# A change to a kernel

A Trainium2 kernel in raw Bass. Each change is traced through the code before it is run; then its result is given, and at the end why.

## The inputs

From the reference program:

~~~python
D_MODEL = 1024
BATCH = 1
SEQ = 256
DEPTH = 1
N_HEADS = 8
N_KV = 2
HEAD_DIM = 64
HPG = N_HEADS // N_KV
NSA_WIDTH = N_HEADS * HEAD_DIM
KV_WIDTH = N_KV * HEAD_DIM
ROPE_DIM = HEAD_DIM // 4
ROPE_THETA = 500000.0
CMP_BLOCK = 32
CMP_STRIDE = 16
SLC_BLOCK = 64
N_SLC = 16
WINDOW = 512
Q_BLOCK = 128
PHI_HIDDEN = 256
N_BRANCH = 3
LRU_WIDTH = D_MODEL
LRU_BLOCKS = 8
LRU_BD = LRU_WIDTH // LRU_BLOCKS
LRU_C = 8.0
CONV_W = 4
D_FF = 4 * D_MODEL
EPS = 1e-6
NEG = -1e30
FORCE_SCORE = 1e4
COL_WIDTHS = (NSA_WIDTH,) + (KV_WIDTH,) * 6 + (N_BRANCH * N_HEADS, LRU_WIDTH, LRU_WIDTH, 2 * D_MODEL)
IN_COLS = sum(COL_WIDTHS)
DEPTH_2 = 2
D_FF_2 = 2816
D_MIX = D_MODEL
N_KV_HEADS = 2
GROUP = N_HEADS // N_KV_HEADS
ATTN_W = N_HEADS * HEAD_DIM
KV_W = N_KV_HEADS * HEAD_DIM
CONV_CH = D_MIX - ATTN_W
CONV_WIDTH = 31
WINDOW_2 = 128
BLOCK = 128
ROT_DIM = HEAD_DIM // 4
PLE_DIM = 256
IN_W = ATTN_W + 2 * KV_W + 2 * CONV_CH
_drawn_inputs = setup_inputs
def setup_inputs(seed=0):
    out = dict(first_inputs(seed))
    for name, value in second_inputs(seed + 1).items():
        if name != "x":
            out[name + "_2"] = value
    return out
def setup_inputs(seed=0):
    import zlib
    import numpy as np
    out = dict(_drawn_inputs(seed))
    spreads = {}
    factors = {'norm1_w': 6.987,
     'q_norm_w': 8.0,
     'k_norm_w': 8.0,
     'phi_k_pos': 8.0,
     'phi_v_pos': 64.0,
     'conv_b': 3.979,
     'lru_ba': 22.187,
     'lru_bx': 8.0,
     'norm2_w': 3.159,
     'ffn1_norm_2': 8.0,
     'mix_norm_2': 3.561,
     'sinks_2': 44.008,
     'conv_ln_g_2': 37.936,
     'conv_ln_b_2': 43.544,
     'attn_out_norm_2': 46.048,
     'conv_out_norm_2': 48.432,
     'ffn2_norm_2': 8.0,
     'ple_norm_2': 59.728,
     'final_norm_2': 8.677,
     'conv_b_2': 8.0}
    for name, (base, spread) in spreads.items():
        noise = np.random.default_rng([zlib.crc32(name.encode()), seed]).standard_normal(out[name].shape)
        drawn = base * np.exp(spread * noise) if base else spread * noise
        out[name] = __import__('jax').numpy.asarray(drawn.astype(out[name].dtype))
    for name, factor in factors.items():
        out[name] = (out[name] * factor).astype(out[name].dtype)
    return out
~~~

## The kernel

This version passes the check below. Parts that the changes do not touch are left out, as marked.

~~~python
from contextlib import ExitStack
import numpy as np
import concourse.bass as bass
from concourse import mybir
F32 = mybir.dt.float32
F32R = mybir.dt.float32r
I32 = mybir.dt.int32
ALU = mybir.AluOpType
ACT = mybir.ActivationFunctionType
AX_X = mybir.AxisListType.X
P = 128
S = 256
TT = S // P
D = 1024
KD = D // P
# ... lines 16 to 18 left out
NEG = -1e30
HEADS, HD, KV = 8, 64, 2
PAIRS = HEADS // 2
ROT = HD // 4
HALF = ROT // 2
THETA = 500000.0
CMP_BLOCK, CMP_STRIDE = 32, 16
NCMP = (S - CMP_BLOCK) // CMP_STRIDE + 1
ROWS_C = KV * NCMP
KPHI = CMP_BLOCK * HD // P
PHI = 256
TAPS1 = 4
FF1 = 4096
KF1 = FF1 // P
OFF_KV, OFF_KW, OFF_XR, OFF_YR, OFF_GM = 512, 1024, 1304, 2328, 3352
W_KW = OFF_XR - OFF_KW
LAYERS = 2
FF2 = 2816
KF2 = FF2 // P
TAPS2 = 31
CONV = 512
KC = CONV // P
QUAD = P // KC
PHI_PART = P // QUAD
# ... lines 43 to 48 stand in the diff
KPLE = PLE // P
HALFW = COLS // 2
UPS = FF2 // HALFW
STAGE, SPLIT = 8, 4
SBUF_FIRST, LINE = 16512, 512
V1 = dict(norm1=0, norm2=8, conv_w=16, conv_b=48, ba=56, bx=64, lam=72, pos_k=80, pos_v=96)
NV1 = 112
V2 = dict(ffn1=0, mix=8, ffn2=16, attn=24, conv=28, conv_b=32, ln_g=36, ln_b=40)
NV2 = 44
STATS = dict(rstd=0, attn=TT, ple=2 * TT, e=4 * TT, half=5 * TT, q=7 * TT, conv=8 * TT, warm=9 * TT, last=11 * TT, ffn=14 * TT, norm=15 * TT)
C_STATS = 16 * TT
C_ID, C_EPS, C_M1, C_M2, C_ROPE, C_ROPEC, C_CMASK, C_ROWOK, C_INV, C_SEL, C_SELM, C_FOLD, C_END = np.cumsum(
    [0, P, 1, S, S, TT * 2 * ROT, 2 * ROT, TT * NCMP, TT, HALF, HEADS * NCMP, HEADS, QUAD]).tolist()
C_EARLY = C_M1
class Count:
    def __init__(self, const, terms=()):
        self.const, self.terms = const, [t for t in terms if t[0] is not None and t[1]]
    def __add__(self, n):
        return Count(self.const + n, self.terms)
    def slot(self, n):
        assert all(c % n == 0 for _, c in self.terms)
        return self.const % n
    def lap(self, n):
        assert all(c % n == 0 for _, c in self.terms)
        return Count(self.const // n, [(r, c // n) for r, c in self.terms])
    def value(self, times=1):
        v = self.const * times
        for r, c in self.terms:
            v = r * (c * times) + v
        return v
def wait(eng, sem, count, times=1):
    v = count.value(times)
    if not isinstance(v, int) or v > 0:
        eng.wait_ge(sem, v)
# ... lines 83 to 149 left out
    def link(self, ins):
        self.after(self.note(ins))
# ... lines 152 to 181 left out
def build(nc, a, consts, out, layers=LAYERS):
    ctx = ExitStack()
    with ctx:
# ... lines 185 to 201 left out
        taps2 = sb("taps2", [P, LAYERS, 2 * KC * TAP_PAIRS])
        taps_late = sb("taps_late", [P, LAYERS, LATE * KC])
# ... lines 204 to 215 left out
        x_hi = sb("x_hi", [P, KD, S], F32R)
        x_lo = sb("x_lo", [P, KD, S], F32R)
        h = sb("h", [P, TT, D])
        xs = sb("xs", [P, TT, D])
        rawt = xs[0:TAPS2 * KC, 1, 0:LAYERS * P].rearrange("p (l n) -> p l n", l=LAYERS)
        ang = xs[:, 0, 0:3 * TT * HALF].rearrange("p (i t f) -> p i t f", i=3, t=TT)
        x_rt, th, raw1, raw2, gate, x2, diag = overlay(
# ... lines 223 to 225 left out
            [("diag", [P, 2 * KC, PAIRS_PE, QUAD])])
# ... lines 227 to 272 left out
        y = sb("y", [P, KC, S], stack=mix2)
# ... lines 274 to 278 left out
        ysq = sm2[:, 0, :].rearrange("p (n s) -> p n s", n=KC)
# ... lines 280 to 295 left out
        u_t = sb("u_t", [P, 2 * KC, TAPS2 - 1 + S], stack=lay)
# ... lines 297 to 310 left out
        turns = ctx.enter_context(nc.psum_tensor("turns", [P, 2, 512], F32))
        turn = [turns[:, i, :] for i in range(2)]
# ... lines 313 to 388 left out
        s_in_place = sem("s_in_place")
        s_group_sum = sem("s_group_sum")
        s_norm_cols = sem("s_norm_cols")
        s_shifted = sem("s_shifted")
# ... lines 393 to 431 left out
        def evacuated(eng, name, layer=None):
            n = CHUNKS.at(name, 0, layer)
            wait(eng, acc_free[n.slot(2)], n.lap(2) + 1)
        def turn_read(eng, name, k, layer=None):
            n = TURNS.at(name, k, layer)
            wait(eng, turn_free[n.slot(2)], n.lap(2) + 1)
        def wide_sides(name, i, layer=None):
            d = CHUNKS.at(name, 0, layer).slot(2)
            return (acc[d], pair) if i % 2 == 0 else (acc[1 - d], turns)
        def wide_done(eng, name, i, layer=None, step=None):
# ... lines 442 to 446 left out
        def turns_read(eng, name, count, layer=None):
            for k in range(max(0, count - 2), count):
                turn_read(eng, name, k, layer)
        def shifted_pairs(half, blocks, bank):
            for c in blocks:
                for k in range(2):
                    for i in range(2):
                        quad, at = 2 * k + i, TAPS2 - 1 - i
                        yield (u_t[quad * QUAD:(quad + 1) * QUAD, half * KC + c, at:at + S],
                               bank[c * QUAD:(c + 1) * QUAD, k * S:(k + 1) * S])
# ... lines 457 to 591 left out
        def _(act):
            def split(name, layer=None, step=None, per_step=0, k=0, units=None):
                for i in units if units is not None else range(N_UNITS[name]):
                    n = UNITS.at(name, i + k, layer, step, per_step)
                    wait(act, landed[n.slot(STAGE)], n.lap(STAGE) + 1, 16)
                    if n.const >= SPLIT:
                        wait(act, unit_used, n + (1 - SPLIT))
                    t, w = tiles_of(name), width(name)
                    act.activation(w_hi[:, n.slot(SPLIT), 0:t, 0:w], stage[:, n.slot(STAGE), 0:t, 0:w],
                                   ACT.Copy).then_inc(hi_done, 1)
# ... lines 602 to 647 left out
            def turned_hi(dst, name, k, gain=None, layer=None, step=None, per_step=0, at=None):
                n = TURNS.at(name, k, layer, step, per_step)
                wait(act, turn_done, n + 1)
                bank = turn[n.slot(2)][:, :].rearrange("p (k s) -> p k s", k=2)
# ... lines 652 to 658 left out
            def turned_copy(dst, name, k, layer=None):
                n = TURNS.at(name, k, layer)
                wait(act, turn_done, n + 1)
                act.activation(dst, turn[n.slot(2)][:, :].rearrange("p (k s) -> p k s", k=2),
# ... lines 663 to 673 left out
            def joint_exps_t(name, m, s, probs, layer=None):
                for i in range(2):
                    n = TURNS.at(f"{name}{m}t", i, layer)
                    wait(act, turn_done, n + 1)
                    act.activation(probs[:, s, i * COLS:(i + 1) * COLS], turn[n.slot(2)][:, :],
# ... lines 679 to 695 left out
            for i in range(U):
                turned_hi(x_hi, "norm1", i, gain)
# ... lines 698 to 725 left out
            for k in range(2):
                n = TURNS.at("z", k)
                wait(act, turn_done, n + 1)
                bank = turn[n.slot(2)][:, :].rearrange("p (k s) -> p k s", k=2)
# ... lines 730 to 738 left out
            def lru_gate(which, k):
# ... lines 740 to 742 left out
                for m in range(2):
                    f = 2 * k + m
                    ins = act.activation(dst[:, f, :], turn[n.slot(2)][:, m * S:(m + 1) * S], ACT.Sigmoid,
# ... lines 746 to 810 left out
            act.activation(ghid_t[:, :, :],
                           turn[n.slot(2)][:, 0:4 * QUAD].rearrange("p (k s) -> p k s", k=4)[:, :, 0:ROWS_C],
# ... lines 813 to 850 left out
            act.activation(pc_t[:, :], turn[n.slot(2)][0:HEADS * NCMP, 0:S], ACT.Copy).then_inc(turn_free[n.slot(2)], 1)
# ... lines 852 to 889 left out
            for k in range(2):
                turned_hi(x_hi, "merged", k)
            split("nsa1")
            split("o0", units=range(3))
            for k in range(2, 4):
                turned_hi(x_hi, "merged", k)
# ... lines 896 to 938 left out
            def swiglu(f, after, layer, ahead=0):
# ... lines 940 to 953 left out
                act.activation(r_cols[:, :], turn[n.slot(2)][:, 0:S], ACT.Copy).then_inc(turn_free[n.slot(2)], 1)
# ... lines 955 to 976 left out
            def mix_boundary():
                rms_boundary("La_dn1", "Lmix", x_hi, vec2[:, layer, V2["mix"]:V2["mix"] + KD], "Lq", "La_dn", layer)
            def raw_boundary():
                split("Lb_dn1", layer, units=range(6))
                for k in (0, 1):
                    turned_hi(x_hi, "Lraw", k, None, layer)
                split("Lb_dn1", layer, units=range(6, N_UNITS["Lb_dn1"]))
                split("Lgate0", layer, units=range(3))
                for k in (2, 3):
                    turned_hi(x_hi, "Lraw", k, None, layer)
# ... lines 987 to 990 left out
            def embedding_squares(c):
                evacuated(act, f"Lple{c}", layer)
                for t in range(TT):
                    act.activation(hid2[:, t, :, :].rearrange("p t n -> p (t n)"), e_ple[:, t, c * COLS:(c + 1) * COLS],
                                   ACT.Square, scale=1.0 / D ** 0.5,
                                   accum_out=stat[:, STATS["ple"] + c * TT + t:STATS["ple"] + c * TT + t + 1]).then_inc(s_ple, 1)
            def warm(i):
                return stat[:, STATS["warm"] + i:STATS["warm"] + i + 1]
            for layer in range(layers):
# ... lines 1000 to 1024 left out
                split("Lca", layer, units=range(1, 2))
                joint_exps_t("Latt", 0, 0, pt2, layer)
                joint_exps("Latt", 1, 1, sm2, negm2, dsum2, layer, esink2)
                n = TURNS.at("Latt0v", 0, layer)
                wait(act, turn_done, n + 1)
                act.activation(mixt2[:, :, 0:P], turn[n.slot(2)][:, :].rearrange("p (n q) -> p n q", q=P),
                               ACT.Copy).then_inc(turn_free[n.slot(2)], 1)
                split("Lca", layer, units=range(2, 3))
                joint_exps_t("Latt", 1, 1, pt2, layer)
                joint_exps("Latt", 2, 0, sm2, negm2, dsum2, layer, esink2)
                n = TURNS.at("Latt1v", 0, layer)
                wait(act, turn_done, n + 1)
                act.activation(mixt2[:, 0:2, P:S], turn[n.slot(2)][:, 0:2 * P].rearrange("p (n q) -> p n q", q=P),
                               ACT.Copy).then_inc(turn_free[n.slot(2)], 1)
                split("Lca", layer, units=range(3, U))
                split("Lple0", layer)
                joint_exps_t("Latt", 2, 0, pt2, layer)
                b = chunk_done("Lcg", layer)
                rows_scaled(lambda t: sig[:, t, :], lambda t: acc[b][:, t, :], ACT.Sigmoid).then_inc(acc_free[b], 1)
                split("Lple1", layer)
                split("Lout_a0", layer, units=[0])
                act.wait_ge(s_zero, 3)
                for k in range(2):
                    if k == 1:
# ... lines 1049 to 1055 stand in the diff
                act.activation(att_sq, mixt2[:, :, :].rearrange("p n q -> p (n q)"), ACT.Square).then_inc(s_sqattn, 1)
                for k in range(2):
                    for p in (2 * k, 2 * k + 1):
                        at = V2["attn"] + p
                        ins = act.activation(x_hi[:, p, :], mixt2[:, p, :], ACT.Copy, scale=vec2[:, layer, at:at + 1])
                    ins.then_inc(s_mixhi, 1)
# ... lines 1062 to 1068 stand in the diff
                    act.activation(ysq[:, pair_of, :], y[:, pair_of, :], ACT.Square).then_inc(s_ysq, 1)
                rows = stat[:, STATS["attn"]:STATS["attn"] + TT]
# ... lines 1071 to 1076 stand in the diff
                wait(act, score_done, SCORES.at("Lsum", 2, layer))
                act.activation(stat[:, STATS["norm"]:STATS["norm"] + TT], score[:, 0:TT], ACT.Sqrt,
                               bias=eps).then_inc(score_free, 1)
                act.activation(warm(2), eps, ACT.Silu)
                split("Lout_c0", layer, units=[1])
                def silu_rows(n):
                    wait(act, s_yn, Count(n // 2 + 1, [(layer, 2)]))
                    act.activation(y[:, n, :], y[:, n, :], ACT.Silu, scale=vec2[:, layer, V2["ln_g"] + n:V2["ln_g"] + n + 1],
                                   bias=vec2[:, layer, V2["ln_b"] + n:V2["ln_b"] + n + 1]).then_inc(s_silu, 1)
                def rows_hi(n):
                    wait(act, s_silu, Count(n + 1, [(layer, KC)]))
# ... lines 1088 to 1095 stand in the diff
                rows_hi(2)
                group_squares(0, s_silu, Count(2, [(layer, KC)]))
                rows_hi(3)
                group_squares(1, s_silu, Count(4, [(layer, KC)]))
                split("Lout_c1", layer, units=[0])
                act.activation(warm(3), eps, ACT.Sqrt)
                wait(act, score_done, SCORES.at("Lsum", 4, layer))
                act.activation(stat[:, STATS["conv"]:STATS["conv"] + TT], score[:, 0:TT], ACT.Sqrt,
                               bias=eps).then_inc(score_free, 1)
                split("Lout_c1", layer, units=[1])
                embedding_squares(1)
                rms_boundary("Lout_c1", "Lb_norm", x2_hi, vec2[:, layer, V2["ffn2"]:V2["ffn2"] + KD], "Lb_up0", "Lout_c", layer, 2)
                root(stat[:, STATS["e"]:STATS["e"] + TT], "Lple", bias=eps, layer=layer)
                swiglu("b", raw_boundary, layer)
                split("Lgate1", layer, units=range(3))
                act.activation(warm(0), eps, ACT.Sigmoid)
                if layer + 1 == layers:
                    split("Lgate1", layer, units=[3])
                b = chunk_done("Lgate0", layer)
                act.activation(sig[:, :, :], acc[b][:, :, :], ACT.Sigmoid).then_inc(s_sigs, 1)
                if layer + 1 < layers:
                    split("Lgate1", layer, units=[3])
                if layer + 1 < layers:
                    split("La_up0", layer + 1, units=[0])
# ... lines 1120 to 1154 left out
        def _(dve):
            chain = Chain(dve, dve_chain)
            link, note, after = chain.link, chain.note, chain.after
            def split(name, layer=None, step=None, per_step=0, k=0, units=None):
                for i in units if units is not None else range(N_UNITS[name]):
                    n = UNITS.at(name, i + k, layer, step, per_step)
                    wait(dve, hi_done, n + 1)
                    t, w = tiles_of(name), width(name)
                    dve.tensor_tensor(w_lo[:, n.slot(SPLIT), 0:t, 0:w], stage[:, n.slot(STAGE), 0:t, 0:w],
                                      w_hi[:, n.slot(SPLIT), 0:t, 0:w].bitcast(F32), ALU.subtract).then_inc(lo_done, 1)
# ... lines 1165 to 1196 left out
            def turned_lo(hi, lo, name, k, gain=None, layer=None, step=None, per_step=0, at=None):
                n = TURNS.at(name, k, layer, step, per_step)
                wait(dve, turn_hi, HI_TURNS.at(name, k + 1, layer, step, per_step))
                bank = turn[n.slot(2)][:, :].rearrange("p (k s) -> p k s", k=2)
# ... lines 1201 to 1213 left out
            def add_residual(name, c, scale, layer=None):
# ... lines 1215 to 1224 left out
                dve.sem_inc(s_h, 1)
            def rotate(x, table, tmp, x1_x2, between=lambda i: None):
# ... lines 1227 to 1229 left out
                between(0)
# ... lines 1231 to 1233 left out
                between(1)
# ... lines 1235 to 1237 left out
            def rotate_heads(first, end, table, qk=qk, ropet=ropet, between=lambda i: None):
# ... lines 1239 to 1241 left out
                return rotate(x, part, [ropet[:, :, first:end, 0:HALF], ropet[:, :, first:end, HALF:ROT]],
                              (x[:, :, :, 0:HALF], x[:, :, :, HALF:ROT]), between)
            def joint_maxima(name, m, s, exps, mask, neg, layer=None, of_sink=None, halfway=lambda: None):
# ... lines 1245 to 1261 left out
                if of_sink is None:
                    dve.sem_inc(s_negm, 1)
# ... lines 1264 to 1287 left out
            def mixed_in(name, m, mixed, layer=None):
                n = TURNS.at(f"{name}{m}v", 0, layer)
                wait(dve, turn_done, n + 1)
                if m == 0:
                    dst, src = mixed[:, :, 0:P], turn[n.slot(2)][:, :].rearrange("p (n q) -> p n q", q=P)
                else:
                    dst = mixed[:, 2 * (m - 1):2 * m, P:S]
                    src = turn[n.slot(2)][:, 0:2 * P].rearrange("p (n q) -> p n q", q=P)
# ... lines 1296 to 1300 left out
            def vector_in(k, plan, done, free, bank, dst, cols):
# ... lines 1302 to 1304 left out
                dve.sem_inc(s_vec, 1)
# ... lines 1306 to 1315 left out
            for i in range(U):
                turned_lo(x_hi, x_lo, "norm1", i, gain)
# ... lines 1318 to 1391 left out
            def lru_out(k):
# ... lines 1393 to 1396 left out
                dve.tensor_tensor(xk, turn[n.slot(2)][:, :].rearrange("p (k s) -> p k s", k=2), xk,
# ... lines 1398 to 1443 left out
            rotate_heads(0, 12, ct[:, C_ROPE:C_ROPE + TT * 2 * ROT].rearrange("p (t r) -> p t r", t=TT),
                         between=beside_rotation).then_inc(s_qk, 1)
# ... lines 1446 to 1463 left out
            dve.tensor_copy(kvc[:, :, :], turn[n.slot(2)][0:ROWS_C, 0:2 * HD].rearrange("p (i d) -> p i d", i=2)).then_inc(
# ... lines 1465 to 1475 left out
            dve.tensor_tensor(vb[:, :, :], turn[n.slot(2)][0:HEADS * NCMP, 0:HD].unsqueeze(1).to_broadcast([HEADS * NCMP, HEADS, HD]),
# ... lines 1477 to 1489 left out
            def compressed_keys():
# ... lines 1491 to 1493 left out
                for i in range(2):
                    ins = dve.tensor_copy(kb[i * HD:(i + 1) * HD, :, i, :],
                                          turn[n.slot(2)][i * HD:(i + 1) * HD, 0:ROWS_C].rearrange("p (g n) -> p g n", g=KV))
# ... lines 1497 to 1503 left out
            bank = turn[n.slot(2)]
# ... lines 1505 to 1547 left out
            for k in range(2):
# ... lines 1549 to 1551 left out
                dve.tensor_tensor(dst, dst, turn[n.slot(2)][:, :].rearrange("p (n q) -> p n q", q=S),
# ... lines 1553 to 1581 left out
            dve.sem_inc(s_mixo, 1)
# ... lines 1583 to 1603 left out
            for k in range(2):
                turned_lo(x_hi, x_lo, "merged", k)
# ... lines 1606 to 1609 left out
            for k in range(2, 4):
                turned_lo(x_hi, x_lo, "merged", k)
# ... lines 1612 to 1654 left out
            taps_to = taps2[:, :, :].rearrange("p l (h c j) -> p l h c j", h=2, c=KC)
            for c in range(KC):
                for quad in range(KC):
# ... lines 1658 to 1661 left out
            dve.tensor_copy(taps_late[:, :, :], by_row[:, :, 2 * PAIRS_PE * KC:TAPS2 * KC]).then_inc(score_free, 1)
            link(dve.tensor_reduce(quad_ident, ident.rearrange("p (q m) -> p m q", q=KC), AX_X, ALU.add))
# ... lines 1664 to 1684 left out
            def swiglu(f, layer, between=lambda i: None, ahead=0):
# ... lines 1686 to 1727 left out
                dve.sem_inc(acc_free[CHUNKS.at(f"L{f}_up0", 0, layer).slot(2)], 1)
                after(half_r)
                for i in range(U, N_UNITS[f"L{f}_dn0"]):
# ... lines 1731 to 1733 left out
                    between(i)
# ... lines 1735 to 1743 left out
            dve.sem_inc(acc_free[b], 1)
            for layer in range(layers):
# ... lines 1746 to 1751 left out
                def diagonals(i):
                    if i == U:
                        wait(dve, unit_used, UNITS.at(f"La_up{UPS - 1}", U, layer))
                    if i in (U, U + 3):
                        for n in range(KC) if i == U else range(KC, 2 * KC):
# ... lines 1757 to 1763 left out
                rms_boundary(["La_dn0", "La_dn1"], "Lmix", x_hi, x_lo, vec2[:, layer, V2["mix"]:V2["mix"] + KD], "Lq", layer, "ffn")
# ... lines 1765 to 1780 left out
                dve.wait_ge(s_neg_sinks, layer + 1)
                joint_maxima("Latt", 0, 0, sm2, 1, negm2, layer, esink2)
                split("Lca", layer, units=range(1))
                joint_weights("Latt", 0, 0, sm2, dsum2, coef2, None, layer, esink2)
                split("Lca", layer, units=range(1, 2))
                joint_maxima("Latt", 1, 1, sm2, 1, negm2, layer, esink2)
                joint_weights("Latt", 1, 1, sm2, dsum2, coef2, None, layer, esink2)
                split("Lca", layer, units=range(2, 3))
                joint_maxima("Latt", 2, 0, sm2, 1, negm2, layer, esink2)
                joint_weights("Latt", 2, 0, sm2, dsum2, coef2, None, layer, esink2)
                split("Lca", layer, units=range(3, U))
                split("Lple0", layer)
                evacuated(dve, "Lcg", layer)
                for t in range(TT):
                    ins = dve.tensor_scalar(sig[:, t, :], sig[:, t, :], stat[:, t:t + 1], None, ALU.mult)
                link(ins)
                b = chunk_done("Lca", layer)
                dve.tensor_tensor(u[:, :, :], acc[b][:, :, :], sig[:, :, :], ALU.mult).then_inc(acc_free[b], 1)
                split("Lple1", layer)
                mixed_in("Latt", 2, mixt2, layer)
                for m in (1, 2):
                    turn_read(dve, f"Latt{m}v", 0, layer)
                dve.sem_inc(s_mixo, 1)
                dve.wait_ge(s_zero, 3)
# ... lines 1805 to 1815 stand in the diff
                        for k in range(2):
                            f = 2 * k + half
                            at = (LATE - 1 - back) * KC + f
                            w, rows = taps_late[:, layer, at:at + 1], bank[:, k * S:(k + 1) * S - back]
                            if back == 0:
                                bias = vec2[:, layer, V2["conv_b"] + f:V2["conv_b"] + f + 1]
                                ins = dve.tensor_scalar(y_late[:, f, :], rows, w, bias, ALU.mult, ALU.add)
                            else:
                                ins = dve.scalar_tensor_tensor(y_late[:, f, back:S], rows, w, y_late[:, f, back:S],
                                                               ALU.mult, ALU.add)
                        if back < LATE - 1:
# ... lines 1827 to 1832 stand in the diff
                    late_taps(half)
                split("Lout_a0", layer)
                for k in range(2):
                    wait(dve, s_mixhi, Count(k + 1, [(layer, 2)]))
                    for p in (2 * k, 2 * k + 1):
                        at = V2["attn"] + p
                        ins = dve.scalar_tensor_tensor(x_lo[:, p, :], mixt2[:, p, :], vec2[:, layer, at:at + 1],
                                                       x_hi[:, p, :].bitcast(F32), ALU.mult, ALU.subtract)
                    ins.then_inc(s_mixlo, 1)
                split("Lout_a1", layer, units=range(1))
                wait(dve, s_conv, Count(1, [(layer, 1)]))
                for k in range(2):
                    of = slice(2 * k, 2 * k + 2)
                    dve.tensor_tensor(y[:, of, :], pair[:, k, :].rearrange("p (n s) -> p n s", s=S), y_late[:, of, :],
                                      ALU.add).then_inc(s_yin, 1)
                def sum_groups(src, half):
                    return note(dve.tensor_tensor(group_sums[:, half, :], src[:, 2 * half, :], src[:, 2 * half + 1, :],
                                                  ALU.add))
                def sum_halves(summed):
                    after(summed)
                    dve.tensor_tensor(all_sums, group_sums[:, 0, :], group_sums[:, 1, :], ALU.add).then_inc(s_group_sum, 1)
                wait(dve, s_yin, Count(2, [(layer, 2)]))
                summed = note(dve.tensor_tensor(group_sums[:, :, :], y[:, 0:2, :], y[:, 2:4, :], ALU.add))
                sum_halves(summed)
                split("Lout_a1", layer, units=range(1, 2))
                at = STATS["attn"]
                wait(dve, s_rattn, Count(1, [(layer, 1)]))
                dve.sem_inc(turn_free[TURNS.at("Lrows", 0, layer).slot(2)], 1)
                attn_factors = note(dve.reciprocal(stat[:, at:at + TT], stat[:, at:at + TT]))
# ... lines 1862 to 1868 left out
                dve.sem_inc(score_free, 1)
# ... lines 1870 to 1877 left out
                add_residual("Lout_a0", 0, stat[:, at:at + TT], layer)
# ... lines 1879 to 1884 left out
                dve.sem_inc(score_free, 1)
                for n in range(KC):
                    wait(dve, s_convhi, Count(n + 1, [(layer, KC)]))
                    dve.scalar_tensor_tensor(x_lo[:, 4 + n, :], y[:, n, :], vec2[:, layer, V2["conv"] + n:V2["conv"] + n + 1],
                                             x_hi[:, 4 + n, :].bitcast(F32), ALU.mult, ALU.subtract).then_inc(s_convlo, 1)
# ... lines 1890 to 1895 left out
                add_residual("Lout_a1", 1, stat[:, at:at + TT], layer)
# ... lines 1897 to 1922 left out
                for k in (0, 1):
                    turned_lo(x_hi, x_lo, "Lraw", k, None, layer)
# ... lines 1925 to 1928 left out
                for k in (2, 3):
                    turned_lo(x_hi, x_lo, "Lraw", k, None, layer)
# ... lines 1931 to 1947 left out
                dve.sem_inc(acc_free[CHUNKS.at("Lgate0", 0, layer).slot(2)], 1)
# ... lines 1949 to 1958 left out
                if layer + 1 < layers:
# ... lines 1960 to 1962 left out
                    dve.sem_inc(acc_free[CHUNKS.at("Lgate1", 0, layer).slot(2)], 1)
# ... lines 1964 to 1967 left out
            wait(dve, s_h, RESIDUAL.at("Lgate", 2, layers - 1))
            normed(slice(COLS, D), top).then_inc(s_normed, 1)
            dve.wait_ge(s_last, 2)
            dve.tensor_reduce(stat[:, 0:1], parts[:, 0:1, 0:2], AX_X, ALU.add).then_inc(s_row_sum, 1)
            left, right = slice(COLS, COLS + HALFW), slice(COLS + HALFW, D)
            gated_residual(left, 2, low)
            wait(dve, s_h, RESIDUAL.at("Lgate", 3, layers - 1))
            normed(left, low).then_inc(s_normed, 1)
            dve.wait_ge(s_last, 3)
            part = stat[:, at + 2 * TT + 1:at + 2 * TT + 2]
            dve.tensor_reduce(part, parts[:, 1:2, 0:2], AX_X, ALU.add).then_inc(s_row_sum, 1)
            gated_residual(right, 3, low)
            wait(dve, s_h, RESIDUAL.at("Lgate", 4, layers - 1))
            dve.wait_ge(s_row_sum, 2)
            dve.tensor_tensor_reduce(sm2[:, 1, right], h[:, 1, right], h[:, 1, right], scale=1.0 / D, scalar=part,
                                     op0=ALU.mult, op1=ALU.add, accum_out=stat[:, 1:2]).then_inc(s_row_sum, 1)
            dve.wait_ge(s_row_root, 1)
            dve.reciprocal(stat[:, 0:TT], stat[:, 0:TT]).then_inc(s_row_scale, 1)
            dve.wait_ge(s_row_scale, 1)
            dve.scalar_tensor_tensor(xs[:, 1, right], h[:, 1, right], stat[:, 1:2], gn[:, right], ALU.mult, ALU.mult)
            dve.wait_ge(s_normed, 3)
            dve.tensor_scalar(xs[:, 1, left], xs[:, 1, left], stat[:, 1:2], None, ALU.mult).then_inc(s_result[1], 1)
            dve.tensor_scalar(xs[:, 0, COLS:], xs[:, 0, COLS:], stat[:, 0:1], None, ALU.mult).then_inc(s_result[0], 1)
# ... lines 1991 to 1997 stand in the diff
                    wait(pe, acc_free[c.slot(2)], c.lap(2))
                last = N_UNITS[name] * tiles - 1
                for i in range(N_UNITS[name]) if units is None else units:
                    n = UNITS.at(name, i + k * N_UNITS[name], layer, step, 2 * N_UNITS[name])
                    for q in range(tiles):
                        kt = i * tiles + q
                        ready(kt)
                        if q == 0:
                            wait(pe, lo_done, n + 1)
                        wh, wl = w_hi[:, n.slot(SPLIT), q, 0:w], w_lo[:, n.slot(SPLIT), q, 0:w]
                        for t in range(TT if bank is None else 1):
                            if bank is None:
                                dst = acc[c.slot(2)][:, t, 0:w]
# ... lines 2011 to 2016 stand in the diff
                    mm.then_inc(unit_used, 1)
            def turned(name, k, pieces, layer=None, step=None, per_step=0):
                n = TURNS.at(name, k, layer, step, per_step)
                if n.const >= 2:
                    wait(pe, turn_free[n.slot(2)], n.lap(2))
                at = 0
                for src in pieces:
                    rows_in, cols_in = src.shape
                    mm = pe.transpose(turn[n.slot(2)][0:cols_in, at:at + rows_in], src, ident[0:rows_in, 0:rows_in])
                    at += rows_in
                mm.then_inc(turn_done, 1)
            def pieces(src, k):
                return [src[:, t, f * P:(f + 1) * P] for f in (2 * k, 2 * k + 1) for t in range(TT)]
            def turn_rows(name, src, count, layer=None):
                for k in range(count):
                    turned(name, k, pieces(src, k), layer)
            def free(plan, sem_free, name, k, layer=None):
                wait(pe, sem_free, plan.at(name, k, layer))
            def joint_scores(name, m, q, keys, kbase, layer=None):
                t, (heads_in, w) = min(m, 1), joint_heads(m)
                per = heads_in // 2
                free(SCORES, score_free, name, m, layer)
                for k in range(per):
# ... lines 2040 to 2049 left out
            def joint_values(name, m, s, probs, v, layer=None):
# ... lines 2051 to 2053 left out
                for x in range(2):
                    g = x if m == 0 else m - 1
                    for i in range(2):
# ... lines 2057 to 2059 left out
                        mm = pe.matmul(turn[n.slot(2)][i * HD:(i + 1) * HD, at:at + 2 * P], v(0 if m == 0 else x, g), src,
# ... lines 2061 to 2075 left out
            def first_unit(i):
# ... lines 2077 to 2081 left out
                for q in range(UNIT_K):
# ... lines 2083 to 2086 left out
                    for t in range(TT):
                        product(q, t, x_hi, w_hi, start=i == 0 and q == 0)
                    if q == 0:
                        turn_read(pe, "norm1", i)
                    for t in range(TT):
                        product(q, t, x_lo, w_hi)
# ... lines 2093 to 2095 left out
                for q in range(UNIT_K):
# ... lines 2097 to 2100 left out
                    for t in range(TT):
                        mm = product(q, t, x_hi, w_lo, stop=i + 1 == U and q + 1 == UNIT_K)
# ... lines 2103 to 2110 left out
            chunk("q", x_hi, x_lo, ready=vectors_in)
# ... lines 2112 to 2115 left out
            chunk("kw", x_hi, x_lo)
            chunk("xr0", x_hi, x_lo)
# ... lines 2118 to 2124 left out
            def fill(name, units):
                chunk(name, x_hi, x_lo, units=units)
            def next_turn(name, k=0, layer=None):
                n = TURNS.at(name, k, layer)
                wait(pe, turn_free[n.slot(2)], n.lap(2))
                return turn[n.slot(2)]
# ... lines 2131 to 2170 left out
            pe.sem_inc(score_done, 1)
# ... lines 2172 to 2280 left out
            chunk("lru0", lru_hi, lru_lo, ready=attention_in)
            pe.wait_ge(s_nsalo, 2)
            chunk("nsa0", nsa_hi, nsa_lo)
            chunk("lru1", lru_hi, lru_lo, ready=merged_first)
            chunk("nsa1", nsa_hi, nsa_lo)
            def first_half(name, residual, last, layer=None):
                def ready(kt):
# ... lines 2288 to 2291 left out
                return ready
            def second_half(name, residual, layer=None, count=2):
                def ready(kt):
# ... lines 2295 to 2300 left out
                return ready
            chunk("o0", x_hi, x_lo, ready=merged_second)
            chunk("o1", x_hi, x_lo, ready=first_half("norm2", "o", "o1"))
            def wide_chunk(name, i, hidden, chunk_slot, others_free, layer=None, step=None, ready=lambda kt: None,
# ... lines 2305 to 2314 left out
                for first in range(0, U, 2):
# ... lines 2316 to 2318 left out
                    for unit, n in both:
                        for q, m in products:
                            kt = unit * UNIT_K + q
                            if m == 0 and i == 0:
                                ready(kt)
# ... lines 2324 to 2336 left out
            def ff_chunk(i, step=None, ready=lambda kt: None):
# ... lines 2338 to 2342 left out
                wide_chunk("f0", i, "ff", "d0", others_free, None, step, ready)
            ff_chunk(0, ready=second_half("norm2", "o"))
# ... lines 2345 to 2348 left out
            def last_ff(kt):
                if kt == 0:
                    wait(pe, s_hid_lo, HIDDEN.at("ff", NF - 1))
                elif kt == 5 * UNIT_K:
                    rows_t = TAPS2 * KC
# ... lines 2354 to 2361 left out
            chunk("d0", f_hi, f_lo, ready=last_ff)
# ... lines 2363 to 2369 left out
            def norm_rest(residual, layer):
                def ready(kt):
# ... lines 2372 to 2377 left out
                return ready
            chunk("d1", f_hi, f_lo, ready=lambda kt: norm_first(kt, 20, RESIDUAL.at("d", 1), 0))
            def swiglu(f, layer, first=lambda kt: None, last=lambda kt: None):
# ... lines 2381 to 2389 left out
                def up_chunk(i, step=None, ready=lambda kt: None, order=range(4)):
                    wide_chunk(f"L{f}_up0", i, f"L{f}_hid", f"L{f}_up0", others_free, layer, step, ready, order)
                factors_in = TURNS.at(f"L{f}_r", 0, layer).slot(2)
                up_chunk(0, ready=first)
# ... lines 2394 to 2402 left out
                        wait(pe, s_hid_lo, HIDDEN.at(f"L{f}_hid", UPS - 2, layer))
                    elif kt == KF2 - 2 * HALFW // P:
                        wait(pe, s_hid_lo, HIDDEN.at(f"L{f}_hid", UPS - 1, layer))
                    elif kt == KF2 - HALFW // P:
                        wait(pe, s_hid_lo, HIDDEN.at(f"L{f}_hid", UPS, layer))
                wait(pe, wide_free, HIDDEN.at(f"L{f}_hid", UPS - 1, layer))
                chunk(f"L{f}_dn0", g_hi, g_lo, layer, ready=last_hid)
                chunk(f"L{f}_dn1", g_hi, g_lo, layer, ready=last)
            for layer in range(layers):
                swiglu("a", layer, norm_rest(RESIDUAL.at("La_dn", 0, layer), layer),
                       first_half("Lmix", "La_dn", "La_dn1", layer))
                mix_rest = second_half("Lmix", "La_dn", layer)
                def embedding_in(kt):
                    mix_rest(kt)
                    if kt == KD - UNIT_K:
                        wait(pe, s_pcur, Count(1, [(layer, 1)]), 16)
                        turned("Lp", 0, pieces(pcur, 0), layer)
                chunk("Lq", x_hi, x_lo, layer, ready=embedding_in)
                def conv_round(half, weights, src, first, last):
                    for c in range(KC):
                        for k in range(2):
                            rows_in, n = slice(2 * k * QUAD, 2 * (k + 1) * QUAD), half * KC + c
                            mm = pe.matmul(pair[c * QUAD:(c + 1) * QUAD, k, half * S:(half + 1) * S], weights(rows_in, n),
                                           src(rows_in, n), start=first, stop=last)
# ... lines 2427 to 2432 stand in the diff
                                            lambda rows_in, n: u_t[rows_in, n, 2 * j:2 * j + S], j == 0, j == PAIRS_PE - 1)
                    mm.then_inc(s_conv, 1)
                def values_of_layer(s, g):
                    return vv2[:, s, g * HD:(g + 1) * HD]
                def beside_gate(kt):
                    if kt == 1:
                        wait(pe, s_kd, Count(2, [(layer, 1)]))
                        turned("Lk", 0, pieces(kd2[:, :, :, :, :].rearrange("p t b i d -> p t (b i d)"), 0), layer)
                    elif kt == 2:
                        turn_read(pe, "Lk", 0, layer)
                        turns_read(pe, "Lq", 2, layer)
                        joint_scores("Latt", 0, qt2, kt2, 0, layer)
                    elif kt == 7:
                        joint_scores("Latt", 1, qt2, kt2, 0, layer)
                        joint_turns("Latt", 0, 0, sm2, layer)
                def beside_conv_in(kt):
                    if kt == 0:
                        joint_values("Latt", 0, 0, pt2, values_of_layer, layer)
                    elif kt == 1:
                        joint_scores("Latt", 2, qt2, kt2, 0, layer)
                    elif kt == 2:
                        joint_turns("Latt", 1, 1, sm2, layer)
                    elif kt == 3:
# ... lines 2456 to 2458 left out
                chunk("Lkv", x_hi, x_lo, layer)
                wait(pe, s_qk, Count(2, [(layer, 2)]))
                turn_rows("Lq", qk2[:, :, 0:HEADS, :].rearrange("p t n d -> p t (n d)"), 2, layer)
                chunk("Lcg", x_hi, x_lo, layer, ready=beside_gate)
                chunk("Lca", x_hi, x_lo, layer, ready=beside_conv_in)
# ... lines 2464 to 2468 left out
                chunk("Lple0", pl_hi, pl_lo, layer, ready=lambda kt: conv_in_turn(0) if kt == 1 else None)
                conv_in_turn(1)
                chunk("Lple1", pl_hi, pl_lo, layer)
# ... lines 2472 to 2478 left out
                def row_factors_spread(kt):
                    if kt == 0:
                        free(SCORES, score_free, "Lsum", 1, layer)
                        wait(pe, s_group_sum, Count(2, [(layer, 3)]))
                        for t in range(TT):
                            mm = pe.matmul(score[:, t:t + 1], all_sums[:, t * P:(t + 1) * P], mean[:, 0:1],
                                           start=True, stop=True)
                        mm.then_inc(score_done, 1)
                    elif kt == 1:
                        wait(pe, s_norm_cols, Count(1, [(layer, 1)]))
                        for t in range(TT):
                            column = stat[:, STATS["norm"] + t:STATS["norm"] + t + 1]
                            mm = pe.matmul(score[:, t * P:(t + 1) * P], column.to_broadcast([P, P]), ident,
                                           start=True, stop=True)
                        mm.then_inc(score_done, 1)
                pe.wait_ge(s_zero, 3)
                wait(pe, s_mixlo, Count(2, [(layer, 2)]))
                def squares_mean(kt):
                    if kt == 0:
                        wait(pe, s_att_sums, Count(2, [(layer, 2)]))
                        bank = next_turn("Lrows", 0, layer)
                        for t in range(TT):
                            mm = pe.matmul(bank[:, t:t + 1], att_sums[:, 2 * S + t * P:2 * S + (t + 1) * P], mean[:, 0:1],
                                           start=True, stop=True)
                        mm.then_inc(turn_done, 1)
# ... lines 2504 to 2510 stand in the diff
                        wait(pe, s_group_sum, Count(3, [(layer, 3)]))
                        free(SCORES, score_free, "Lsum", 3, layer)
                        for t in range(TT):
                            mm = pe.matmul(score[:, t:t + 1], all_sums[:, t * P:(t + 1) * P], mean[:, 0:1],
                                           start=True, stop=True)
                        mm.then_inc(score_done, 1)
                chunk("Lout_c0", x_hi[:, 4:, :], x_lo[:, 4:, :], layer, ready=row_means)
                chunk("Lout_c1", x_hi[:, 4:, :], x_lo[:, 4:, :], layer, ready=first_half("Lb_norm", "Lout_c", "Lout_c1", layer))
                swiglu("b", layer, second_half("Lb_norm", "Lout_c", layer),
                       first_half("Lraw", "Lb_dn", "Lb_dn1", layer))
                chunk("Lgate0", x_hi, x_lo, layer, ready=second_half("Lraw", "Lb_dn", layer))
                if layer + 1 < layers:
                    chunk("Lgate1", x_hi, x_lo, layer, ready=lambda kt: norm_first(
                        kt, KD // 2, RESIDUAL.at("Lgate", 1, layer), layer + 1))
            c = CHUNKS.at("Lgate1", 0, layers - 1)
            wait(pe, acc_free[c.slot(2)], c.lap(2))
            def last_rows(bank, t, cols):
                for kt in range(KD):
                    n = UNITS.at("Lgate1", kt // UNIT_K, layers - 1)
                    wait(pe, lo_done, n + 1)
                    wh, wl = (w[:, n.slot(SPLIT), kt % UNIT_K, cols] for w in (w_hi, w_lo))
                    xh, xl = (x[:, kt, t * P:(t + 1) * P] for x in (x_hi, x_lo))
                    pe.matmul(bank, xh, wh, start=kt == 0, stop=False)
# ... lines 2534 to 2555 left out
~~~

## The check

Each version is built for the chip and then run in the instruction-level simulator with its race detector on. The run must end, and the outputs must be finite and agree with the reference within bounds. A version can fail by a data race, a semaphore race, a deadlock, NaN or inf, wrong values, a read of memory that it has not written, or a refusal by the build. The simulator fills memory that was never written with NaN and refuses most reads of bytes that still belong to an earlier tile. The race detector takes semaphore waits and drains, with what follows from them, as order. Queue order serves between TensorE's matmuls and transposes, except in the row-tile case below; on another engine it does not order a compute instruction's write after an earlier compute instruction's read, whatever the distance. It also counts as data races, when nothing orders them, two engines on one PSUM bank and 32-partition quadrant, reads included; two matmuls from different row tiles of one tiling mode into one bank and quadrant; and two Pool instructions in which different Q7 cores both read or both write the same 16 partitions, the cores being counted from each operand's start partition. A wait on an engine's compute instruction covers its earlier compute instructions. Most reads of SBUF or PSUM bytes last written under another tensor's name are refused, padding included.

## Change 1, to the kernel above

~~~diff
--- before.py
+++ after.py
@@ -43,6 +43,7 @@
 PHI_ROUNDS = 2 * KPHI // PHI_PART
 TAP_PAIRS = (TAPS2 + 1) // 2
 PAIRS_PE = 14
+ACT_BLOCKS = (2, 3)
 LATE = TAPS2 - 2 * PAIRS_PE
 WINDOW = 128
 PLE = 256
@@ -1049,7 +1050,7 @@
                         split("Lout_a0", layer, units=[1])
                     n = TURNS.at("Lu", k, layer)
                     wait(act, turn_done, n + 1)
-                    for copy_to, copy_from in shifted_pairs(k, range(KC // 2), turn[n.slot(2)]):
+                    for copy_to, copy_from in shifted_pairs(k, range(ACT_BLOCKS[k]), turn[n.slot(2)]):
                         ins = act.activation(copy_to, copy_from, ACT.Copy)
                     ins.then_inc(s_shifted, 1)
                 wait(act, s_mixo, Count(2, [(layer, 1)]))
@@ -1062,7 +1063,6 @@
                 for c in range(2):
                     embedding_out(c)
                 split("Lout_a1", layer)
-                embedding_squares(0)
                 def group_squares(half, ready, count):
                     wait(act, ready, count)
                     pair_of = slice(2 * half, 2 * half + 2)
@@ -1071,6 +1071,7 @@
                 n = TURNS.at("Lrows", 0, layer)
                 wait(act, turn_done, n + 1)
                 act.activation(rows, turn[n.slot(2)][:, 0:TT], ACT.Sqrt, bias=eps).then_inc(s_rattn, 1)
+                embedding_squares(0)
                 split("Lout_c0", layer, units=[0])
                 for half in range(2):
                     group_squares(half, s_centred, Count(half + 1, [(layer, 2)]))
@@ -1088,8 +1089,8 @@
                     act.activation(x_hi[:, 4 + n, :], y[:, n, :], ACT.Copy,
                                    scale=vec2[:, layer, V2["conv"] + n:V2["conv"] + n + 1]).then_inc(s_convhi, 1)
                 silu_rows(0)
+                rows_hi(0)
                 silu_rows(1)
-                rows_hi(0)
                 rows_hi(1)
                 silu_rows(2)
                 silu_rows(3)
@@ -1805,11 +1806,9 @@
                 def shifted_half(k):
                     n = TURNS.at("Lu", k, layer)
                     wait(dve, turn_done, n + 1)
-                    for copy_to, copy_from in shifted_pairs(k, range(KC // 2, KC), turn[n.slot(2)]):
+                    for copy_to, copy_from in shifted_pairs(k, range(ACT_BLOCKS[k], KC), turn[n.slot(2)]):
                         ins = dve.tensor_copy(copy_to, copy_from)
-                    link(ins)
-                    wait(dve, s_shifted, Count(k + 1, [(layer, 2)]))
-                    dve.sem_inc(s_in_place, 1)
+                    ins.then_inc(s_in_place, 1)
                 def late_taps(half):
                     bank = turn[TURNS.at("Lu", half, layer).slot(2)]
                     for back in range(LATE):
@@ -1827,6 +1826,8 @@
                             link(ins)
                     ins.then_inc(s_late_taps, 1)
                     wait(dve, s_late_taps, Count(half + 1, [(layer, 2)]))
+                    wait(dve, s_shifted, Count(half + 1, [(layer, 2)]))
+                    wait(dve, s_in_place, Count(half + 1, [(layer, 2)]))
                     dve.sem_inc(turn_free[TURNS.at("Lu", half, layer).slot(2)], 1)
                 for half in range(2):
                     shifted_half(half)
@@ -1991,7 +1992,7 @@
         @block.tensor
         def _(pe):
             def chunk(name, hi, lo, layer=None, step=None, k=0, ready=lambda kt: None, bank=None,
-                      units=None):
+                      units=None, between=lambda kt: None):
                 c = CHUNKS.at(name, k, layer, step, 2) if bank is None else None
                 w, tiles = width(name), tiles_of(name)
                 if bank is None and c.const >= 2 and (units is None or 0 in units):
@@ -2011,6 +2012,8 @@
                                 xh, xl = hi[:, kt, t * P:(t + 1) * P], lo[:, kt, t * P:(t + 1) * P]
                             else:
                                 dst, xh, xl = bank, hi[:, kt, :], lo[:, kt, :]
+                            if t:
+                                between(kt)
                             pe.matmul(dst, xh, wh, start=kt == 0, stop=False)
                             pe.matmul(dst, xh, wl, start=False, stop=False)
                             mm = pe.matmul(dst, xl, wh, start=False, stop=kt == last)
@@ -2427,6 +2430,7 @@
                     return mm
                 def conv():
                     for half in range(2):
+                        wait(pe, s_shifted, Count(half + 1, [(layer, 2)]))
                         wait(pe, s_in_place, Count(half + 1, [(layer, 2)]))
                         for j in range(PAIRS_PE):
                             mm = conv_round(half, lambda rows_in, n: diag[rows_in, n, j, :],
@@ -2504,7 +2508,7 @@
                     elif kt == 2:
                         feature_means()
                 chunk("Lout_a0", x_hi, x_lo, layer, ready=squares_mean)
-                chunk("Lout_a1", x_hi, x_lo, layer, ready=row_factors_spread)
+                chunk("Lout_a1", x_hi, x_lo, layer, between=row_factors_spread)
                 def row_means(kt):
                     wait(pe, s_convlo, Count(kt + 1, [(layer, KC)]))
                     if kt == 3:
~~~

### Trace

**Step 1. The hunks in order.**
- `ACT_BLOCKS = (2, 3)` is a new Python constant.
- In the ScalarE body, the `Lu` copies take blocks `range(ACT_BLOCKS[k])` instead of `range(2)`. They touch a `turn` bank, `u_t` and `s_shifted`.
- `embedding_squares(0)` moves from before `group_squares` to after the `s_rattn` root. It touches `hid2`, `e_ple`, `stat` and `s_ple`.
- `rows_hi(0)` moves ahead of `silu_rows(1)`. It touches `x_hi[:, 4]` and `s_convhi`.
- In the VectorE `shifted_half`, the remaining blocks are copied. `link(ins)`, the `s_shifted` wait and the `sem_inc` give way to `ins.then_inc(s_in_place, 1)`.
- The end of `late_taps` gains waits on `s_shifted` and `s_in_place` before `turn_free`.
- `chunk` gains `between`, called when `t` is 1. `Lout_a1` passes `row_factors_spread` there instead of as `ready`.
- `conv` on TensorE waits on `s_shifted` as well as `s_in_place`.

**Step 2. Coverage of the shifted blocks.** QUAD is 32, because KC = 512/128 = 4 and P // KC = 32. `shifted_pairs` yields, for block c, four pairs (k, i) with source `bank[c * QUAD:(c + 1) * QUAD, k * S:(k + 1) * S]`.

For half 0, ScalarE takes c = 0, 1 (8 copies, partitions 0-63) and VectorE takes c = 2, 3 (8 copies, partitions 64-127). For half 1, ScalarE takes c = 0, 1, 2 (12 copies, partitions 0-95) and VectorE takes c = 3 (4 copies, partitions 96-127).

Every block is written exactly once. The destinations `u_t[quad..., half * KC + c, at:at + S]` differ in c between the engines, so the writes are disjoint. The copy sources are in disjoint quadrants of the bank, and the Trainium skill's PSUM page says different quadrants of one bank may be accessed at once. The copies against each other are clean.

**Step 3. Semaphore totals.** `s_shifted` rises by 1 per half, from the last ScalarE copy, and `s_in_place` by 1 per half, from the last VectorE copy. That is 2 per layer each, matching `Count(half + 1, [(layer, 2)])`. Each has a single incrementing engine.

Does TensorE still see both sides before reading `u_t`? `conv` waits on both semaphores at half + 1, and a wait on a compute instruction covers that engine's earlier compute instructions. This closes.

**Step 4. What runs on VectorE after its copies.** The loop is `for half in range(2): shifted_half(half)` and then `late_taps(half)`. In `late_taps`, `bank = turn[TURNS.at("Lu", half, layer).slot(2)]` is the same bank. LATE = 31 - 28 = 3. The reads are `rows = bank[:, k * S:(k + 1) * S - back]`, with all 128 partitions as source.

First trip, half 0, back 0, k 0: `dve.tensor_scalar(y_late[:, 0, :], bank[:, 0:256], w, bias, ...)` reads quadrants 0 to 3. At the same stage ScalarE runs `act.activation(copy_to, copy_from, ACT.Copy)`, reading quadrants 0 and 1 of that bank.

Question: what makes VectorE's read follow ScalarE's copies? Formerly `wait(dve, s_shifted, Count(k + 1, ...))` at the end of `shifted_half` did. That line is deleted there. The replacement stands after the loops over `back`, after `wait(dve, s_late_taps, ...)`, and so covers only the `turn_free` increment.

**Step 5. Searching for another order.** Before the first late tap VectorE waits on `turn_done` n + 1, which TensorE raises, and earlier on `s_zero` 3. ScalarE waits on the same two. These order both engines after TensorE and GpSimd, not after each other.

The `link(ins)` inside `late_taps` waits only on VectorE's own chain, and only after back 0 and back 1. Those waits come too late for the first reads and carry nothing from ScalarE. The hunk prints every line from `shifted_half` to `for back in range(LATE):`, and the kernel text continues directly, so no wait is hidden between them.

In the other direction, ScalarE's copies wait on nothing that VectorE raises after the late taps of the same half.

**Step 6. Middle and last trips.** Half 0, back 1 reads `bank[:, 0:255]` and back 2 reads `bank[:, 0:254]`, all quadrants again, still before the `s_shifted` wait.

For half 1, VectorE has passed `s_shifted` 1 (relative to the layer) at the end of half 0, but that covers only the first eight ScalarE copies. ScalarE then has twelve copies over quadrants 0, 1 and 2, while VectorE has only four before its late taps. ScalarE also has `split("Lout_a0", layer, units=[1])` to do first when k is 1. Overlap is therefore likely in half 1, and the lack of order is certain in both halves.

These are reads against reads, so the values in PSUM are not at stake. However, the Trainium skill's PSUM page states that ScalarE and VectorE reading one bank and quadrant at once raise `PSUM_COLLISION`, and the check counts reads. This suspicion leads to a fault.

**Step 7. The release of the bank.** The final waits on `s_late_taps`, `s_shifted` and `s_in_place` precede `dve.sem_inc(turn_free[...], 1)`. All readers finish before TensorE reuses the bank. The release is sound and does not repair step 5.

**Step 8. `between`.** With `bank is None`, t runs over 0 and 1, so `between(kt)` fires once per kt, between two complete three-matmul groups. At kt 0 it waits for score space and `s_group_sum` 2, then writes `score[:, 0:2]`. At kt 1 it waits on `s_norm_cols`.

`score` is a separate accumulator from `acc`, so a `start=True` there does not clear the bits of the open group. The waits move three matmuls later in TensorE's queue, and nothing printed shows their producers needing the end of `Lout_a1`. No cycle appears.

**Step 9. The ScalarE moves.** `rows_hi(0)` waits on `s_silu` 1, which `silu_rows(0)` just ahead raises; `silu_rows(1)` needs `s_yn` 1, already met. The order of `s_convhi` stays n = 0, 1, 2, 3.

`embedding_squares(0)` now follows `s_rattn`. It still waits through `evacuated(act, "Lple0")`, and its `s_ple` increments still precede `embedding_squares(1)`. What shares bytes with `hid2` is left out. No printed line turns this into a fault.

**Step 10. Weighing.** Coverage, counts, the TensorE interleave and the ScalarE moves hold on the printed lines. The moved `s_shifted` wait leaves VectorE's full-partition reads of the `Lu` bank unordered with ScalarE's reads of quadrants 0-1, then 0-2. This is missing on every schedule, already in layer 0, half 0. The forecast is a data race reported as a PSUM bank conflict.

Verdict before the run: it fails with a data race (chance of passing: 4 in 100).

### Result

The version failed with a data race.

~~~text
PsumBankConflict: PSUM bank conflict (core 0): DVE READ(turns) and the earlier Activation READ(turns) both use PSUM bank 4, partitions 0-31, and nothing orders them: the earlier instruction is Activation instruction #535 and engine DVE is only synchronized with Activation instructions through #530.
Prior Instruction I-2123 : ACT Activation out=[dt.float32@u_t_set+219677:[[2288, 32], [1, 256]]] in=[dt.float32@turns_set+256:[[1024, 32], [1, 256]], 0, 1, 0] func=ActivationFunctionType.Copy 
Current Instruction I-4437 : DVE TensorScalarPtr out=[dt.float32@pt2_set:[[2048, 128], [1, 256]]] in=[dt.float32@turns_set:[[1024, 128], [1, 256]], dt.float32@taps_late_set+8:[[24, 128], [1, 1]], dt.float32@vec2_set+32:[[132, 128], [1, 1]]] op0=AluOpType.mult reverse0=False op1=AluOpType.add reverse1=False apply_transpose=False is_tensor_scalar_addr=False is_scalar_tensor_tensor=False is_tensor_tensor_scan=False negate_second_output=False 
~~~

## Trying a fix

Step 4 found it. I-4437, with `taps_late_set+8` and `vec2_set+32`, is layer 0's first late tap (half 0, back 0, k 0); I-2123 is ScalarE copy #535 of block 0, k 1. VectorE knows ScalarE only through #530, so the `s_shifted` wait must precede the taps.

~~~diff
--- before.py
+++ after.py
@@ -1811,4 +1811,5 @@
                     ins.then_inc(s_in_place, 1)
                 def late_taps(half):
+                    wait(dve, s_shifted, Count(half + 1, [(layer, 2)]))
                     bank = turn[TURNS.at("Lu", half, layer).slot(2)]
                     for back in range(LATE):
@@ -1827,5 +1828,4 @@
                     ins.then_inc(s_late_taps, 1)
                     wait(dve, s_late_taps, Count(half + 1, [(layer, 2)]))
-                    wait(dve, s_shifted, Count(half + 1, [(layer, 2)]))
                     wait(dve, s_in_place, Count(half + 1, [(layer, 2)]))
                     dve.sem_inc(turn_free[TURNS.at("Lu", half, layer).slot(2)], 1)
~~~

The wait covers ScalarE's last copy of the half and so its earlier ones, ahead of every full-partition tap; `turn_free` still follows it. Counts stay 1 per half, and ScalarE's copies need nothing from the same half's taps, so no cycle arises. VectorE's copies still signal `s_in_place` without waiting for ScalarE. The remaining risk is a second fault from the moved `embedding_squares(0)` or `between`, whose surroundings are partly left out. Chance of passing: 86 in 100.

The patched version passed the check.

The pass confirms that a `s_shifted` wait at the top of `late_taps` orders both halves' taps after ScalarE's copies; nothing was run on a chip. This cures the fault and gives up just the overlap of the taps with those copies. By the printed lines the end of `shifted_half`, where the wait stood before, would serve too.

## Why change 1 failed

The rule is in the check's text: two engines on one PSUM bank and quadrant need an order, reads included, although their columns differ. Before the change, the `s_shifted` wait at the end of `shifted_half` gave it. The Trainium skill's PSUM page gives ScalarE-read against VectorE-read as `PSUM_COLLISION`, with mostly wrong data for the colliding readers, so the fault would be real on a chip whenever the two overlap (not run there).

The trace in hindsight. The forecast was right. Steps 4 and 5 decided it and hold: the deleted `s_shifted` wait, its replacement placed after the taps, and no other order. The message confirms them at the trip that step 4 chose. Half 1, argued in step 6, was not reported by the message; the patched version's wait stands in `late_taps`, which is called for each half, and covers both. Step 8's statement that `score` is separate from `acc` rested on left-out lines. The pass settles for the check the doubts about `between` and the `embedding_squares(0)` move, since the patched version leaves both as they were. It settles nothing about the chip.

To carry over. When a wait on another engine's copies out of a PSUM bank is moved later, look for accesses now ahead of it that touch any of the quadrants those copies read, since two engines' accesses to one bank and quadrant need an order, reads included, even on different columns.
